# A change to a kernel

A Trainium2 kernel in raw Bass. Each change is traced through the code before it is run; then its result is given, and at the end why.

## The inputs

From the reference program:

~~~python
D_MODEL = 1024
BATCH = 1
SEQ = 512
DEPTH = 1
CHUNK = 64
MIX_WIDTH = D_MODEL
ATTN_WIDTH = MIX_WIDTH // 2
N_HEADS = 8
HEAD_DIM = ATTN_WIDTH // N_HEADS
POOL_WIDTH = MIX_WIDTH - ATTN_WIDTH
POOL_WINDOWS = (2, 4, 8, 16)
N_POOL_GROUPS = len(POOL_WINDOWS)
POOL_GROUP = POOL_WIDTH // N_POOL_GROUPS
IN_WIDTH = 3 * ATTN_WIDTH + N_HEADS + POOL_WIDTH
D_FF = -(-(8 * D_MODEL) // (3 * 256)) * 256
Q_BLOCK = 128
EPS = 1e-6
DEPTH_2 = 2
ROPE_THETA = 500000.0
NORM_EPS = 1e-6
N_MIXERS = 2
DA_HEADS = 8
DA_HEAD_DIM = D_MODEL // (2 * DA_HEADS)
DA_ROT = DA_HEAD_DIM // 4
MLA_HEADS = 16
MLA_Q_RANK = 384
MLA_KV_RANK = 256
MLA_NOPE = 64
MLA_ROPE = 32
MLA_V = 64
FFN_HIDDEN = 2816
CONV_WIDTH = 3
N_DA_LAYERS = (DEPTH_2 + N_MIXERS - 1) // N_MIXERS
N_MLA_LAYERS = DEPTH_2 // N_MIXERS
_drawn_inputs = setup_inputs
def setup_inputs(seed=0):
    out = dict(first_inputs(seed))
    for name, value in second_inputs(seed + 1).items():
        if name != "x":
            out[name + "_2"] = value
    return out
def setup_inputs(seed=0):
    import zlib
    import numpy as np
    out = dict(_drawn_inputs(seed))
    spreads = {}
    factors = {'attn_norm_g_2': 4.182,
     'ffn_norm_g_2': 6.633,
     'da_lam_q1_2': 8.0,
     'da_subln_g_2': 7.915,
     'mla_q_norm_g_2': 21.463,
     'mla_kv_norm_g_2': 23.728,
     'ffn_conv_b_2': 6.418,
     'final_norm_g_2': 32.286}
    for name, (base, spread) in spreads.items():
        noise = np.random.default_rng([zlib.crc32(name.encode()), seed]).standard_normal(out[name].shape)
        drawn = base * np.exp(spread * noise) if base else spread * noise
        out[name] = __import__('jax').numpy.asarray(drawn.astype(out[name].dtype))
    for name, factor in factors.items():
        out[name] = (out[name] * factor).astype(out[name].dtype)
    return out
~~~

## The kernel

This version passes the check below. Parts that the changes do not touch are left out, as marked.

~~~python
from contextlib import ExitStack
import concourse.bass as bass
from concourse import mybir
P = 128
S = 512
D = 1024
NF = 22
SLOT = 1024
FW = 528
EPS = 1e-6
PARTS = (range(0, 4), range(4, 8), range(8, 11))
BIG = float(2.0 ** 100)
# ... lines 13 to 17 left out
C_ID, C_MA, C_MC, C_ONE = 0, 128, 256, 384
C_SEL = 512
C_BASE = 520
# ... lines 21 to 23 left out
C_END = 778
V_N1, V_N2, V_FG, V_AN, V_FN, V_PS, V_QN, V_KN, V_SL, V_CV = 0, 8, 16, 24, 40, 56, 60, 63, 65, 66
V_END = 66 + 352
class Tok:
    def __init__(self, sem, val):
        self.sem, self.val = sem, val
class Eng:
    def __init__(self, sem):
        self.sem, self.n, self.q, self.seen = sem, 0, [], {}
    def wait(self, *toks):
        for t in toks:
            if isinstance(t, (list, tuple)):
                self.wait(*t)
            elif t is not None and self.seen.get(id(t.sem), 0) < t.val:
                self.seen[id(t.sem)] = t.val
                self.q.append(("w", t.sem, t.val))
    def do(self, fn, sig=True):
        self.q.append(("i", fn, sig))
        if sig:
            self.n += 1
            return Tok(self.sem, self.n)
        return None
    def run(self, e):
        for it in self.q:
            if it[0] == "w":
                e.wait_ge(it[1], it[2])
            elif it[0] == "d":
                it[1](e).then_inc(it[2], 16)
            elif it[2]:
                it[1](e).then_inc(self.sem, 1)
            else:
                it[1](e)
class Slot:
    def __init__(self, i):
        self.i, self.free, self.ready = i, [], []
class Slots:
    def __init__(self, n, wanted):
        self.fr = [Slot(i) for i in range(n)]
        self.wanted = wanted
    def get(self):
        while not self.fr:
            self.wanted()
        s = self.fr.pop(0)
        s.ready = []
        return s
    def put(self, s, *toks):
        s.free = list(toks)
        self.fr.append(s)
def build(nc, a, out):
    with ExitStack() as ctx:
        def sb(name, shape, dt):
            return ctx.enter_context(nc.sbuf_tensor(name, shape, dt))
        def sem(name):
            return ctx.enter_context(nc.semaphore(name))
        NT, NFS, NB, NRAW, NSP = 34, 9, 8, 2, 3
        XT = sb("XT", [P, 8, S], F32)
        RAW = sb("RAW", [P, NRAW, SLOT], F32)
        WH = sb("WH", [P, NSP, SLOT], F32R)
        WL = sb("WL", [P, NSP, SLOT], F32R)
        CN = sb("CN", [P, C_END], F32)
        RC = sb("RC", [P, 384], F32R)
        VEC = sb("VEC", [P, V_END], F32)
        TOK = sb("TOK", [P, 4, 672], F32)
        FS = sb("FS", [P, NFS, FW], F32)
        R = sb("R", [P, NT, S], F32R)
        KT = sb("KT", [P, 16, S], F32R)
        PT = sb("PT", [P, 2, 20 * P], F32R)
        KPE = sb("KPE", [P, 4, 32], F32)
        SM = sb("SM", [P, 640], F32)
        BK = [ctx.enter_context(nc.psum_tensor(f"bk{i}", [P, S], F32)) for i in range(NB)]
        s_pe, s_dve, s_act, s_pool = sem("s_pe"), sem("s_dve"), sem("s_act"), sem("s_pool")
        s_raw = [sem(f"s_raw{i}") for i in range(NRAW)]
        pe, dve, act, pool, sp = Eng(s_pe), Eng(s_dve), Eng(s_act), Eng(s_pool), Eng(None)
# ... lines 97 to 102 stand in the diff
                    later.pop(0)()
        def flush():
# ... lines 105 to 111 stand in the diff
                later.extend(x[n] for x in lists if n < len(x))
        tiles, fsl, banks = Slots(NT, wanted), Slots(NFS, wanted), Slots(NB, wanted)
        def dma(eng, dst, src, s, cnt):
            eng.q.append(("d", lambda e: e.dma_start(dst, src), s))
            return Tok(s, cnt + 16)
        smc = [0]
        def small(n):
            smc[0] += n
            return slice(smc[0] - n, smc[0])
        def cp(dst, src, scale=1.0):
            return act.do(lambda e: e.activation(dst, src, ACT.Copy, scale=scale))
        def fn(dst, src, f, scale=1.0, bias=0.0, accum=None):
            return act.do(lambda e: e.activation(dst, src, f, scale=scale, bias=bias, accum_out=accum)
                          if accum is not None else e.activation(dst, src, f, scale=scale, bias=bias))
        def tt(eng, dst, x, y, op):
            return eng.do(lambda e: e.tensor_tensor(dst, x, y, op))
        def ts(eng, dst, x, s1, s2, o0, o1=None):
            if o1 is None:
                return eng.do(lambda e: e.tensor_scalar(dst, x, s1, None, o0))
            return eng.do(lambda e: e.tensor_scalar(dst, x, s1, s2, o0, o1))
        def stt(dst, x, s, y, o0, o1):
            return dve.do(lambda e: e.scalar_tensor_tensor(out=dst, in0=x, scalar=s, in1=y, op0=o0, op1=o1))
        def mset(eng, dst, v):
            return eng.do(lambda e: e.memset(dst, v))
        def mm(dst, l, r, start, stop, sig=False):
            return pe.do(lambda e: e.matmul(dst, l, r, start=start, stop=stop), sig)
        def tr(dst, src, sig=False):
            return pe.do(lambda e: e.transpose(dst, src, CN[:, C_ID:C_ID + P]), sig)
# ... lines 140 to 211 left out
        def load(n):
            if n >= len(chunks):
                return
            nk, width, pieces = chunks[n]
            r = n % NRAW
            if n >= NRAW:
                sp.wait(split[n - NRAW])
            dst = RAW[:, r, 0:nk * width].rearrange("p (t c) -> p t c", c=width)
            for o, src in pieces:
                ld[n] = dma(sp, dst[:, :, o:o + src.shape[2]], src, s_raw[r], raw_cnt[r])
                raw_cnt[r] += 16
        def do_split(n):
            nk, width, _ = chunks[n]
# ... lines 225 to 234 left out
        def weights():
            n = at[0]
            at[0] += 1
            while n_split[0] < min(n + NSP, len(chunks)):
                do_split(n_split[0])
                n_split[0] += 1
            nk, width, _ = chunks[n]
            s = n % NSP
            pe.wait(split[n])
            v = [w[:, s, 0:nk * width].rearrange("p (t c) -> p t c", c=width) for w in (WH, WL)]
            return nk, v[0], v[1], n
        def three(dst, lh, ll, rh, rl, first, last, sig):
            mm(dst, lh, rh, first, False)
            mm(dst, lh, rl, False, False)
            return mm(dst, ll, rh, False, last, sig)
        def operand(pair, emit=pe):
            h, l = pair
            while h.ready is None or l.ready is None:
                wanted()
            emit.wait(h.ready, l.ready)
            return h, l
        def take_banks(n):
# ... lines 257 to 263 stand in the diff
                nk, wh, wl, n = weights()
                for m in range(nm):
                    if k == 0:
                        pe.wait(bk[m].free)
                    for j in range(nk):
                        xh, xl = operand(X[k + j])
                        last = k + j == nk_total - 1
                        done[m] = three(BK[bk[m].i][:, :], wh[:, j, m * P:m * P + P], wl[:, j, m * P:m * P + P],
# ... lines 272 to 278 stand in the diff
                later[0:0] = [st for m in range(nm) for st in evict(m0 + m, bk[m], done[m])]
            else:
                put_off(*[evict(m0 + m, bk[m], done[m]) for m in range(nm)])
        def gemm_t(X, nk_total, width, evict):
            bk = take_banks(4)
            k, done = 0, [None] * 4
            while k < nk_total:
                nk, wh, wl, n = weights()
                for t in range(4):
                    if k == 0:
                        pe.wait(bk[t].free)
                    for j in range(nk):
                        xh, xl = operand(X[k + j])
                        h, l = R[:, xh.i, t * P:t * P + P], R[:, xl.i, t * P:t * P + P]
                        dst = BK[bk[t].i][:, 0:width]
                        mm(dst, h, wh[:, j, :], k + j == 0, False)
                        mm(dst, l, wh[:, j, :], False, False)
                        done[t] = mm(dst, h, wl[:, j, :], False, k + j == nk_total - 1, j == nk - 1)
                    if t == 3:
                        used[n] = done[t]
                    pump(2)
# ... lines 300 to 303 left out
        def run(*gens):
            gens = [[g, n, 0] for g, n in gens]
            while gens:
                for gw in sorted(gens, key=lambda x: (x[2] + 1) / x[1]):
                    said = next(gw[0], "end")
                    if said == "end":
                        gens.remove(gw)
                    if said != WAIT:
                        gw[2] += 1
                        break
                else:
                    wanted()
        def put_hl(dst_h, dst_l, src, toks, scale=None, wfree=()):
            act.wait(toks, wfree)
            th = cp(dst_h, src, 1.0 if scale is None else scale)
            dve.wait(toks, th, wfree)
            hb = dst_h.bitcast(F32)
            if scale is None:
                tl = tt(dve, dst_l, src, hb, ALU.subtract)
            else:
                tl = stt(dst_l, src, scale, hb, ALU.mult, ALU.subtract)
            return th, tl
        def rstd(src, n, inv_d, toks):
# ... lines 327 to 330 left out
            first = t
# ... lines 332 to 355 left out
        class Norm:
# ... lines 357 to 367 left out
            def feed(self, f):
                src = XT[:, f, :]
                def halves():
                    if self.split:
                        h, l = self.X[f]
                        sc = self.cols[:, f:f + 1] if self.cols is not None else col(self.g + f)
                        th, tl = put_hl(R[:, h.i, :], R[:, l.i, :], src, xt_tok[f], sc, h.free + l.free)
                        h.ready, l.ready = [th], [tl]
                def square(w):
                    def go():
                        sc = 1.0 if w == 0 else self.sq_cols[:, f:f + 1]
                        act.wait(xt_tok[f])
                        s = fsl.get()
                        act.wait(s.free)
                        t = self.rd = fn(FS[:, s.i, 0:S], src, ACT.Square, scale=sc)
                        if self.acc[w] is None:
                            self.acc[w] = (s, t)
                            return
                        a_, last = self.acc[w]
                        pool.wait(last, t)
                        acc = FS[:, a_.i, 0:S]
                        t2 = tt(pool, acc, acc, FS[:, s.i, 0:S], ALU.add)
                        self.acc[w] = (a_, t2)
                        fsl.put(s, t2)
                    return go
                self.n += 1
                st = [halves, square(0)] + ([square(1)] if self.sq_cols is not None else [])
                return st
            def finish(self, delay=8):
# ... lines 397 to 408 left out
                def root():
# ... lines 410 to 412 left out
                    if r.scaled:
                        r.r8 = SM[:, small(4)]
                        dve.wait(r.tr)
                        r.tr = ts(dve, r.r8, r.r, 0.125, None, ALU.mult)
                def root2():
                    q = SM[:, small(8)]
                    dve.wait(r.tr)
# ... lines 420 to 431 left out
                def diag(src):
                    def go():
                        r.dg = fsl.get()
                        dve.wait(r.dg.free, r.tr)
# ... lines 436 to 450 left out
                nop = lambda: None
                st = [nop] * delay + [sums, nop, root]
                if r.sq_cols is not None:
                    st += [root2]
                if r.bcast:
                    st += [diag((lambda: r.r1) if r.sq_cols is not None else (lambda: r.r)), nop, nop, over]
                later.extend(st)
            def free_x(self, *toks):
                for h, l in self.X:
                    tiles.put(h, *toks)
                    tiles.put(l, *toks)
        xt_tok = [[] for _ in range(8)]
        def add_x(nxt=None):
            def ev(m, bk, tok):
                def add():
                    dve.wait(tok, xt_tok[m])
                    t = tt(dve, XT[:, m, :], BK[bk.i][:, :], XT[:, m, :], ALU.add)
                    xt_tok[m] = [t]
                    banks.put(bk, t)
                return [add] + (nxt.feed(m) if nxt else [])
            return ev
        def last_used():
# ... lines 473 to 494 stand in the diff
               [a[n].rearrange("l (t p) -> (l t) p", p=P) for n in
                ("attn_norm_g_2", "ffn_norm_g_2", "pool_scale", "mla_q_norm_g_2", "mla_kv_norm_g_2", "da_subln_g_2")]
        cnt, r0 = 0, 0
        for v in svec:
# ... lines 499 to 504 stand in the diff
                dst = FS[:, stg[1].i, (2 * l + half) * P:(2 * l + half + 1) * P]
                srcs = [cw[l, 2 * half], cw[l, 1] if half == 0 else cb[l]]
                for n in (0, 1):
# ... lines 508 to 517 stand in the diff
            for hh in range(4):
                lo = 64 if hh % 2 == 0 else 0
                for x in range(2):
                    ap = KT[lo:lo + 64, s * 8 + hh * 2 + x, :].bitcast(F32)
                    tz = mset(pool, ap, 0.0)
                    pool.wait(tz)
# ... lines 524 to 560 stand in the diff
            b = banks.get()
            pe.wait(b.free)
            vb = BK[b.i]
            for n in range(4):
                tv = pe.do(lambda e, n=n: e.transpose(vb[:, 88 * n:88 * n + 88], FS[0:88, stg[1].i, n * P:n * P + P],
                                                      CN[0:88, C_ID:C_ID + 88]), n == 3)
            act.wait(tv)
# ... lines 568 to 575 stand in the diff
        ST = SM[:, small(STN * 8)]
        kset = [0]
        def turn_heads(c0, width, n, ready, dst):
            box = Group()
            def up():
                box.b = banks.get()
                pe.wait(box.b.free, ready())
                for t in range(4):
                    src = TOK[:, t, c0 + n * width:c0 + (n + 1) * width]
                    box.tm = tr(BK[box.b.i][0:width, t * P:t * P + P], src, t == 3)
                tokw["free"] = [box.tm]
# ... lines 587 to 589 left out
        def q_tiles(rows, Q):
            def dst(n, bank, tm):
                h, l = Q[n]
                th, tl = put_hl(R[0:rows, h.i, :], R[0:rows, l.i, :], bank[0:rows, :], [tm], None, h.free + l.free)
                h.ready, l.ready = [th], [tl]
                return th, tl
            return dst
        def k_tiles(base):
            def dst(n, bank, tm):
                res = []
# ... lines 600 to 625 left out
        def attention(groups, kind, lag):
# ... lines 627 to 632 left out
            def scores(G, bank, q, kidx, i, ck):
                nk = (i + 1) * P
                qh, ql = q
                pe.wait(bank.free, qh.ready, ql.ready, kready[kidx], kready[kidx + 1])
# ... lines 637 to 641 left out
                if ck is not None:
                    pe.wait(ck.ready, G.cq.ready)
                    mm(dst[:, 0:nk], R[:, G.cq.i, sl], R[:, ck.i, 0:nk], False, False)
                return mm(dst[:, nk - P:nk], idr, mask, False, True, True)
            def stage1(u):
                G, h, i = units[u]
                nk = (i + 1) * P
                L = live[u] = Group()
                L.st = u % STN * 8
                L.p, L.tp = [], []
                ck = None
                if kind == "fg":
                    if i == 0:
                        ck = tiles.get()
                        act.wait(ck.free, G.cktok)
                        ck.ready = [cp(R[:, ck.i, :], G.ck, CN[:, C_SEL + G.h0 + h:C_SEL + G.h0 + h + 1])]
                        G.ckh = ck
                    ck = G.ckh
                for c in range(2 if kind == "da" else 1):
# ... lines 661 to 668 left out
                    nm = ST[:, L.st + c:L.st + c + 1]
# ... lines 670 to 674 left out
                    te = fn(FS[:, p.i, 0:nk], BK[b.i][:, 0:nk], ACT.Exp, bias=nm, accum=z)
# ... lines 676 to 684 left out
            def norm(u):
                G, h, i = units[u]
                nk = (i + 1) * P
                L = live[u]
# ... lines 689 to 706 left out
            def turn(u):
                G, h, i = units[u]
                odd = h % 2
                nk = (i + 1) * P
                L = live.pop(u)
# ... lines 712 to 717 left out
                src = BK[b.i][:, 0:nk].rearrange("p (j c) -> p j c", c=P)
# ... lines 719 to 723 left out
            def values(G, h):
# ... lines 725 to 733 left out
                O = BK[b.i]
# ... lines 735 to 746 left out
                if kind == "da":
# ... lines 748 to 753 left out
                    def sums():
# ... lines 755 to 759 left out
                        r, tr_tok, first = rstd(BK[b2.i][:, 0:4], 4, 1.0 / P, tm)
# ... lines 761 to 779 left out
                    post.extend([sums, nop, scaled])
                else:
                    p0 = 64 * (h % 2)
                    r_ = slice(p0, p0 + 64)
                    th, tl = put_hl(R[r_, oh.i, :], R[r_, ol.i, :], O[r_, :], [tm], None, oh.free + ol.free)
                    banks.put(b, th, tl)
                    oh.ready.append(th)
                    ol.ready.append(tl)
                    finished(G, h)
            def finished(G, h):
                if h < nh - 1:
                    return
                G.done = True
                for i in range(8):
                    kfree[G.kbase + i] = [Tok(pe.sem, pe.n)]
                for h_, l_ in G.V:
                    tiles.put(h_, Tok(pe.sem, pe.n))
                    tiles.put(l_, Tok(pe.sem, pe.n))
            n = len(units)
            lag_v = lag + 2
            u = 0
# ... lines 801 to 807 stand in the diff
                v = u - lag_v
                if v >= 0 and v % 4 == 3 and v < n:
                    while len(tiles.fr) < 2:
                        yield WAIT
                    values(*units[v][:2])
                    yield
                elif post:
                    post.pop(0)()
                if 1 <= u < n + 1:
                    norm(u - 1)
                if lag <= u < n + lag:
                    turn(u - lag)
                    yield
                if u >= n:
                    pump()
                u += 1
        def v_tiles():
            return [(tiles.get(), tiles.get()) for _ in range(2)]
        def evict_v(G, t, src, tm, r, view):
# ... lines 827 to 840 left out
        def turned(G):
# ... lines 842 to 844 left out
        def qkv_group(G, g, N, kind, last, before=None, between=None):
            new_group(G)
            def ev_qk(t, bk, tm):
                def go():
                    bank = BK[bk.i]
                    act.wait(tm, tokw["free"], N.tr)
                    cp(TOK[:, t, 0:256], bank[:, 0:256], N.r8[:, t:t + 1])
                    G.tt = cp(TOK[:, t, 256:512], bank[:, 256:512], N.r[:, t:t + 1])
                    banks.put(bk, G.tt)
                return [go]
            yield from gemm_t(N.X, 8, 512, ev_qk)
            while (before and not before.done) or len(tiles.fr) < 4:
                yield WAIT
            G.Q = [(tiles.get(), tiles.get()) for _ in range(2)]
            def turn_in():
                if kind == "da":
                    v = TOK[:, :, 0:512].rearrange("p t (h c) -> p t h c", c=64)
                    cs, sn = (CN[:, o:o + 32].rearrange("p (t c) -> p t c", c=8).unsqueeze(2).to_broadcast([P, 4, 8, 8])
                              for o in (C_CDA, C_SDA))
                    t1, t2 = (TOK[:, :, o:o + 64].rearrange("p t (h c) -> p t h c", c=8) for o in (512, 576))
                    G.tq = [rope(v[:, :, :, 0:8], v[:, :, :, 8:16], cs, sn, t1, t2, [G.tt])]
                else:
                    G.tq = [G.tt]
            later.append(turn_in)
            later.extend([nop] * (10 if kind == "da" else 2))
            steps = [turn_heads(0, P, n, lambda: G.tq, q_tiles(P, G.Q)) for n in (0, 1)]
            steps += [turn_heads(256, P, n, lambda: G.tq, k_tiles(G.kbase)) for n in (0, 1)]
            for x in steps:
                later.extend([x[0], nop, x[1], nop])
            later.append(turned(G))
            extra = kind == "fg" and g == 0
            def ev_v(t, bk, tm):
                def go():
                    bank = BK[bk.i]
                    res = list(evict_v(G, t, bank[:, 0:256], tm, N.r, False))
                    if extra:
                        act.wait(tm, res)
                        res.append(cp(G.flog[:, t * 8:t * 8 + 8], bank[:, 256:264], N.r[:, t:t + 1]))
                        G.tflog = res[-1]
                    banks.put(bk, *res)
                return [go]
            if extra:
                G.flog = SM[:, small(32)]
            if between:
                yield from between
            yield from gemm_v(N.X, 8, 264 if extra else 256, ev_v, G, N.X if last else ())
        def gemm_v(X, nk, width, ev, G, spent=(), first=True):
            keep = []
            def hold(t, bk, tm):
                keep.append((t, bk, tm))
                return [nop]
            yield from gemm_t(X, nk, width, hold)
            for h, l in spent:
                tiles.put(h, last_used())
                tiles.put(l, last_used())
            while len(tiles.fr) < 4:
                yield WAIT
            G.V = v_tiles()
            if first:
                later[0:0] = [st for k in keep for st in ev(*k)]
# ... lines 905 to 955 stand in the diff
            w = 2 << m
            q = Group()
            def scaled():
                q.u = u = fsl.get()
                dve.wait(u.free, tm, N.tb)
                q.tu = tt(dve, FS[:, u.i, 16:FW], BK[bk.i][:, :], N.bc, ALU.mult)
                banks.put(bk, q.tu)
                pool.wait(u.free)
                q.tz = mset(pool, FS[:, u.i, 0:16], 0.0)
            def windows():
# ... lines 966 to 970 left out
                for s in range(m + 1):
                    nx = bufs[s % 2]
                    lo = 2 * sh - 1
                    t = tt(pool, FS[:, nx.i, lo:FW], FS[:, cur.i, lo:FW], FS[:, cur.i, lo - sh:FW - sh], ALU.add)
# ... lines 975 to 992 left out
        def mix():
            nk, wh, wl, n = weights()
            for m in range(4):
# ... lines 996 to 998 left out
                tm = three(BK[b.i][:, :], wh[:, m, :], wl[:, m, :], R[:, h.i, :], R[:, l.i, :], True, True, True)
                used[n] = tm
                tiles.put(h, tm)
                tiles.put(l, tm)
                oh, ol = tiles.get(), tiles.get()
                th, tl = put_hl(R[:, oh.i, :], R[:, ol.i, :], BK[b.i][:, :], [tm], col(V_PS + m), oh.free + ol.free)
                banks.put(b, th, tl)
                oh.ready, ol.ready = [th], [tl]
                MX.append((oh, ol))
                yield
        def pool_part():
            yield from qkv_group(A1, 1, N, "fg", False)
            yield from gemm_f(N.X, 8, 4, ev_pool)
            N.free_x(last_used())
            for _ in range(4):
                h, l = tiles.get(), tiles.get()
                h.ready = l.ready = None
                PO.append((h, l))
            later.append(lambda: fsl.put(N.b, Tok(dve.sem, dve.n)))
            while not A0.done:
                yield WAIT
# ... lines 1020 to 1029 stand in the diff
        NEXT = []
        def ffn(N, value, nxt):
            for part in range(len(PARTS)):
                Gt = []
                for fb in PARTS[part]:
                    yield from gemm_f(N.X, 8, 4, value(fb, {}, N, Gt))
                if part == len(PARTS) - 1:
                    N.free_x(last_used())
                    later.append(lambda: fsl.put(N.b, Tok(dve.sem, dve.n)))
                    nx = nxt()
                    NEXT[:] = [nx]
                    yield from residual(Gt, len(Gt), nx)
                else:
                    yield from residual(Gt, len(Gt))
        def glu_steps(m, keep, box, Gt):
            if m < 2:
                keep[m] = box
                def go():
                    ap = FS[:, box.s.i, 0:S]
# ... lines 1049 to 1068 left out
        def value_plain(fb, keep, N, Gt):
            def ev(m, bk, tm):
                box = Group()
                def scaled():
                    box.s = fsl.get()
                    dve.wait(tm, N.tb, box.s.free)
# ... lines 1075 to 1078 left out
        def value_conv(layer):
            def value(fb, keep, N, Gt):
                def ev(m, bk, tm):
                    ct = V_CV + layer * 176 + (0 if m < 2 else 22) + 2 * fb + m % 2
                    box = Group()
                    def scaled():
                        box.u, box.s = fsl.get(), fsl.get()
                        dve.wait(tm, N.tb, box.u.free)
                        box.t = tt(dve, FS[:, box.u.i, 0:S], BK[bk.i][:, :], N.bc, ALU.mult)
                        banks.put(bk, box.t)
                    def tap2():
                        act.wait(box.t, box.s.free)
                        box.t = fn(FS[:, box.s.i, 0:S], FS[:, box.u.i, 0:S], ACT.Identity, scale=col(ct + 88),
                                   bias=col(ct + 132))
# ... lines 1093 to 1105 left out
        dve.wait(tvec)
# ... lines 1107 to 1109 left out
        N = NEXT[0]
        def settle(f):
            def go():
                dve.wait(N.tb, N.rd, xt_tok[f])
# ... lines 1114 to 1117 left out
        later.extend([settle(f) for f in range(8)])
        lam_s = fsl.get()
        sp.wait(lam_s.free)
        for n, nm in enumerate(("da_lam_q1_2", "da_lam_k1_2", "da_lam_q2_2", "da_lam_k2_2")):
# ... lines 1122 to 1125 left out
        def lam_sums():
# ... lines 1127 to 1134 left out
            t = fn(ls[:, 0:2], ls[:, 0:2], ACT.Exp)
            dve.wait(t)
            t = tt(dve, ls[:, 2:3], ls[:, 1:2], ls[:, 0:1], ALU.subtract)
            dve.wait(t)
            tnl = ts(dve, ls[:, 3:4], ls[:, 2:3], -0.2, None, ALU.add)
            tsg = ts(dve, subg, col(V_SL), 0.8, None, ALU.mult)
            act.wait(tsg)
            dve.wait(tnl)
        later.append(lam_sums)
        Gs = [Group() for _ in range(4)]
        for G in Gs:
            G.nlam, G.subg = ls[:, 3:4], subg
        def seq_da():
            for g in range(1, 4):
                yield from qkv_group(Gs[g], g, N, "da", g == 3, Gs[g - 2] if g > 1 else None,
                                     residual(Gs[0].O, 2) if g == 2 else None)
            for g in (1, 2):
                while not Gs[g].done:
# ... lines 1153 to 1159 stand in the diff
        NM = NEXT[0]
        def ev_lat(c0, w):
            def ev(t, bk, tm):
                def go():
                    act.wait(tm, tokw["free"], NM.tr)
                    NM.tl = cp(TOK[:, t, c0:c0 + w], BK[bk.i][:, 0:w], NM.r[:, t:t + 1])
                    banks.put(bk, NM.tl)
                return [go]
            return ev
        ssq = SM[:, small(8)]
        CX = [(tiles.get(), tiles.get()) for _ in range(5)]
        for h, l in CX:
            h.ready = l.ready = None
        lat = Group()
        def turn_lat(f):
            box = Group()
# ... lines 1176 to 1223 left out
        Gs = [Group() for _ in range(4)]
        def mla_group(G, g, before=None):
            new_group(G)
            def ev_q(t, bk, tm):
                def go():
                    act.wait(tm, tokw["free"])
# ... lines 1230 to 1245 left out
            def ev_kv(t, bk, tm):
                bv = BK[bk.i][:, :].rearrange("p (h c) -> p h c", c=128)
                def keys():
                    act.wait(tm, tokw["free"])
                    tv_ = TOK[:, t, 0:384].rearrange("p (h c) -> p h c", c=96)
                    G.tt = cp(tv_[:, :, 0:64], bv[:, :, 0:64], lat.rkv[:, t:t + 1])
                    if t == 3:
                        pool.wait(tokw["free"], lat.tkpe)
                        for h in range(4):
                            G.tk = pool.do(lambda e, h=h: e.tensor_copy(TOK[:, :, h * 96 + 64:h * 96 + 96],
                                                                        KPE[:, :, :]))
                def vals():
                    banks.put(bk, G.tt, *evict_v(G, t, bv[:, :, 64:128], tm, lat.rkv, True))
                return [keys, vals]
            while before and not before.done:
                yield WAIT
            if g == 2:
                yield from residual(before.O, 2)
            yield from gemm_v(CX[3:5], 2, 512, ev_kv, G, CX if g == 3 else (), False)
            later.append(nop)
            for n in range(4):
                later.extend(turn_heads(0, 96, n, lambda: [G.tk, G.tt], k_tiles96(G.kbase)))
            later.append(turned(G))
            yield
        def seq_mla():
            for g in range(1, 4):
                yield from mla_group(Gs[g], g, Gs[g - 2] if g > 1 else None)
            for g in (1, 2):
                while not Gs[g].done:
# ... lines 1275 to 1281 stand in the diff
        assert at[0] == len(chunks)
        NL = NEXT[0]
        gb = [fsl.get(), fsl.get()]
        sp.wait(gb[0].free, gb[1].free)
        for c in (0, 1):
            tgb = dma(sp, FS[:, gb[c].i, 0:S], a["final_norm_g_2"][512 * c:512 * c + 512].partition_broadcast(P), s_fin, 16 * c)
        outs = []
        dve.wait(tgb)
        flush()
        dve.wait(NL.tr)
        for t in range(4):
            for c in (0, 1):
                b = banks.get()
                pe.wait(b.free, [xt_tok[4 * c + f] for f in range(4)])
                for f in range(4):
                    tm = tr(BK[b.i][:, f * P:f * P + P], XT[:, 4 * c + f, t * P:t * P + P], f == 3)
                o = fsl.get()
                dve.wait(tm, o.free)
                to = stt(FS[:, o.i, 0:S], BK[b.i][:, :], NL.r[:, t:t + 1], FS[:, gb[c].i, 0:S], ALU.mult, ALU.mult)
                banks.put(b, to)
                sp.wait(to)
# ... lines 1303 to 1305 left out
        sp.wait(outs)
# ... lines 1307 to 1326 left out
def shape_constants():
# ... lines 1328 to 1348 left out
    tri = (p[:, None] <= np.arange(S)[None, :]).astype(f)
# ... lines 1350 to 1366 left out
~~~

## The check

Each version is built for the chip and then run in the instruction-level simulator with its race detector on. The run must end, and the outputs must be finite and agree with the reference within bounds. A version can fail by a data race, a semaphore race, a deadlock, NaN or inf, wrong values, a read of memory that it has not written, or a refusal by the build. The simulator fills memory that was never written with NaN and refuses most reads of bytes that still belong to an earlier tile.

## Change 1, to the kernel above

~~~diff
--- before.py
+++ after.py
@@ -97,6 +97,8 @@
         later = []
         class Group:
             done = turned = False
+            gated = True
+            tflog = None
         def pump(n=1):
             for _ in range(n):
                 if later:
@@ -105,7 +107,7 @@
             while later:
                 later.pop(0)()
         def wanted():
-            assert later, "nothing left that frees a slot"
+            assert later, "nothing"
             pump()
         def put_off(*lists):
             for n in range(max(len(x) for x in lists)):
@@ -257,7 +259,7 @@
             while len(banks.fr) <= n:
                 wanted()
             return [banks.get() for _ in range(n)]
-        def gemm_f(X, nk_total, nm, evict, m0=0, first=False):
+        def gemm_f(X, nk_total, nm, evict, m0=0, first=False, rate=2):
             bk = take_banks(nm)
             k, done = 0, [None] * nm
             while k < nk_total:
@@ -272,7 +274,7 @@
                                         R[:, xh.i, :], R[:, xl.i, :], k + j == 0, last, j == nk - 1)
                     if m == nm - 1:
                         used[n] = done[m]
-                    pump(2)
+                    pump(rate)
                     yield
                 k += nk
             if first:
@@ -473,22 +475,25 @@
             return used[at[0] - 1]
         def residual(O, nk, nxt=None):
             for c in (0, 1):
-                yield from gemm_f(O, nk, 4, add_x(nxt), m0=4 * c, first=not nxt)
+                yield from gemm_f(O, nk, 4, add_x(nxt), m0=4 * c, first=not nxt, rate=4 if nk > 4 and c == 0 else 2)
             for h, l in O:
                 tiles.put(h, last_used())
                 tiles.put(l, last_used())
             if nxt:
                 nxt.finish()
-        s_x = [sem(f"s_x{i}") for i in range(4)]
-        s_cv, s_cn, s_st, s_tri, s_lm, s_c, s_fin = sem("s_cv"), sem("s_cn"), sem("s_st"), sem("s_tri"), sem("s_lm"), sem("s_c"), sem("s_fin")
+        s_x = [sem(f"s_x{i}") for i in range(8)]
+        s_id, s_cv, s_cn, s_st, s_tri, s_lm, s_c, s_fin = sem("s_id"), sem("s_cv"), sem("s_cn"), sem("s_st"), sem("s_tri"), sem("s_lm"), sem("s_c"), sem("s_fin")
         s_out = [sem(f"s_out{i}") for i in range(8)]
         x2d = a["x"][0]
-        tx = []
+        tid = dma(act, CN[:, 0:P], a["cst"][:, 0:P], s_id, 0)
+        tx = [[], []]
         xs2 = [fsl.get() for _ in range(4)]
         for t in range(4):
-            dma(sp, TOK[:, t, 0:512], x2d[t * P:t * P + P, 0:512], s_x[t], 0)
-            tx.append([dma(sp, FS[:, xs2[t].i, 0:512], x2d[t * P:t * P + P, 512:1024], s_x[t], 16)])
-        tcn = dma(act, CN[:, :], a["cst"], s_cn, 0)
+            tx[0].append(dma(sp, TOK[:, t, 0:512], x2d[t * P:t * P + P, 0:512], s_x[t], 0))
+        load(0)
+        for t in range(4):
+            tx[1].append(dma(sp, FS[:, xs2[t].i, 0:512], x2d[t * P:t * P + P, 512:1024], s_x[4 + t], 0))
+        load(1)
         stg = [fsl.get() for _ in range(2)]
         svec = [a[n].rearrange("l (t p) -> (l t) p", p=P) for n in
                 ("norm1_g", "norm2_g")] + [a["final_g"].rearrange("(t p) -> t p", p=P)] + \
@@ -499,6 +504,7 @@
             dma(act, FS[r0:r0 + v.shape[0], stg[0].i, 0:P], v, s_st, cnt)
             cnt, r0 = cnt + 16, r0 + v.shape[0]
         tst, cnt = Tok(s_st, cnt), 0
+        tcn = dma(act, CN[:, P:C_END], a["cst"][:, P:C_END], s_cn, 0)
         cw, cb = a["ffn_conv_w_2"], a["ffn_conv_b_2"]
         for l in (0, 1):
             for half in (0, 1):
@@ -508,10 +514,6 @@
                     dma(act, dst[44 * n:44 * n + 44, :], srcs[n].rearrange("(t p) -> t p", p=P), s_cv, cnt)
                     cnt += 16
         tcv = Tok(s_cv, cnt)
-        for n in range(NRAW):
-            load(n)
-        act.wait(tcn)
-        trc = cp(RC[:, :], CN[:, 0:384])
         idr, mac, mch = RC[:, 0:P], RC[:, P:2 * P], RC[:, 2 * P:3 * P]
         tz = None
         for s in range(2):
@@ -524,37 +526,60 @@
         kfree = [[tz] for _ in range(16)]
         kready = [[] for _ in range(16)]
         N = Norm(g=V_N1, scaled=True)
-        pe.wait(tst, tcn)
-        b = banks.get()
-        vb = BK[b.i]
-        tv = pe.do(lambda e: e.transpose(vb[:, 0:66], FS[0:66, stg[0].i, 0:P], CN[0:66, C_ID:C_ID + 66]))
-        act.wait(tv)
-        tvec = cp(VEC[:, 0:66], vb[:, 0:66])
-        banks.put(b, tvec)
-        fsl.put(stg[0], tvec)
-        dve.wait(tvec, tcn, trc)
-        pe.wait(trc)
-        pool.wait(tcn)
-        for c in (0, 1):
+        def x_in(c, f):
+            b = banks.get()
+            pe.wait(b.free)
+            for t in range(4):
+                pe.wait(tx[c][t])
+                src = TOK[:, t, f * P:f * P + P] if c == 0 else FS[:, xs2[t].i, f * P:f * P + P]
+                tm = tr(BK[b.i][:, t * P:t * P + P], src, t == 3)
+            n = 4 * c + f
+            if f % 2:
+                act.wait(tm)
+                tc = cp(XT[:, n, :], BK[b.i][:, :])
+            else:
+                dve.wait(tm)
+                tc = dve.do(lambda e, d=XT[:, n, :], b=BK[b.i][:, :]: e.tensor_copy(d, b))
+            xt_tok[n] = [tc]
+            banks.put(b, tc)
+            if c == 1 and f == 3:
+                for x in xs2:
+                    fsl.put(x, tm)
+            return tm
+        pe.wait(tid)
+        for f in range(4):
+            tm = x_in(0, f)
+            if f == 1:
+                pe.wait(tst)
+                b = banks.get()
+                vb = BK[b.i]
+                tv = pe.do(lambda e: e.transpose(vb[:, 0:66], FS[0:66, stg[0].i, 0:P], CN[0:66, C_ID:C_ID + 66]))
+                act.wait(tv)
+                tvec = cp(VEC[:, 0:66], vb[:, 0:66])
+                banks.put(b, tvec)
+                fsl.put(stg[0], tvec)
+                for e in (dve, act, pool):
+                    e.wait(tvec)
+        tokw = {"free": [tm]}
+        for f in range(4):
+            N.feed(f)[0]()
+        def x_second():
             for f in range(4):
-                b = banks.get()
-                pe.wait(b.free)
-                for t in range(4):
-                    pe.wait(tx[t])
-                    src = TOK[:, t, f * P:f * P + P] if c == 0 else FS[:, xs2[t].i, f * P:f * P + P]
-                    tm = tr(BK[b.i][:, t * P:t * P + P], src, t == 3)
-                dve.wait(tm)
-                tc = dve.do(lambda e, d=XT[:, 4 * c + f, :], b=BK[b.i][:, :]: e.tensor_copy(d, b))
-                xt_tok[4 * c + f] = [tc]
-                banks.put(b, tc)
-                put_off(N.feed(4 * c + f)[:1])
-                if f or c:
-                    pump()
-            if c == 0:
-                tokw = {"free": [tm]}
-        for x in xs2:
-            fsl.put(x, tm)
-        for f in range(8):
+                x_in(1, f)
+                N.feed(4 + f)[0]()
+                later.extend(N.feed(4 + f)[1:])
+                if f == 3:
+                    later.append(conv_vectors)
+                    N.finish(4)
+                yield
+        def ready_constants():
+            act.wait(tcn, tid)
+            trc = cp(RC[:, :], CN[:, 0:384])
+            pe.wait(tcn, trc)
+            for e in (dve, pool):
+                e.wait(tcn, tid)
+        later.append(ready_constants)
+        for f in range(4):
             later.extend(N.feed(f)[1:])
         def conv_vectors():
             pe.wait(tcv)
@@ -568,8 +593,6 @@
             t = cp(VEC[:, V_CV:V_END], vb[:, 0:352])
             banks.put(b, t)
             fsl.put(stg[1], t)
-        later.append(conv_vectors)
-        N.finish(4)
         nop = lambda: None
         ptfree, pttok = [[], []], [[], []]
         STN = 8
@@ -801,7 +824,7 @@
             while u < n + lag_v or post:
                 if u < n:
                     G = units[u][0]
-                    while not G.turned or (kind == "fg" and not tiles.fr):
+                    while not (G.turned and G.gated) or (kind == "fg" and not tiles.fr):
                         yield WAIT
                     stage1(u)
                     yield
@@ -905,51 +928,63 @@
             else:
                 put_off(*[ev(*k) for k in keep])
         A0, A1 = Group(), Group()
-        run((qkv_group(A0, 0, N, "fg", False), 1))
-        flush()
-        tri = fsl.get()
-        sp.wait(tri.free)
-        ttri = dma(sp, FS[:, tri.i, 0:S], a["tri"], s_tri, 0)
+        A0.gated = False
+        run((x_second(), 5), (qkv_group(A0, 0, N, "fg", False), 8))
+        FG = Group()
+        FG.tri = fsl.get()
+        sp.wait(FG.tri.free)
+        ttri = dma(sp, FS[:, FG.tri.i, 0:S], a["tri"], s_tri, 0)
         bf = SM[:, small(8)]
         tbf = dma(sp, bf, a["b_forget"][0].partition_broadcast(P), s_c, 0)
         z, e1, lf = (SM[:, small(32)] for _ in range(3))
         bfb = bf.unsqueeze(1).to_broadcast([P, 4, 8])
         v3 = lambda ap: ap.rearrange("p (t h) -> p t h", h=8)
-        dve.wait(A0.tflog, tbf)
-        t = tt(dve, v3(z), v3(A0.flog), bfb, ALU.add)
-        dve.wait(t)
-        t = stt(e1, z, -1.0, z, ALU.mult, ALU.max)
-        act.wait(t)
-        t = fn(e1, e1, ACT.Exp, scale=-1.0)
-        act.wait(t)
-        t = fn(e1, e1, ACT.Ln, bias=1.0)
-        dve.wait(t)
-        t = stt(lf, z, 0.0, e1, ALU.min, ALU.subtract)
-        b = banks.get()
-        pe.wait(b.free, t, ttri)
-        for k in range(4):
-            tm = mm(BK[b.i][0:8, k * P:S], lf[:, 8 * k:8 * k + 8], FS[:, tri.i, 0:S - k * P], k == 0, k == 3, k == 3)
-        fsl.put(tri, tm)
-        chl, cll = tiles.get(), tiles.get()
-        th, tl = put_hl(R[0:8, chl.i, :], R[0:8, cll.i, :], BK[b.i][0:8, :], [tm], None, chl.free + cll.free)
-        banks.put(b, th, tl)
-        cqf, ckf = fsl.get(), fsl.get()
-        dve.wait(cqf.free, ckf.free)
-        tcq = ts(dve, FS[:, cqf.i, 0:S], XT[:, 0, :], 0.0, CN[:, C_BASE:C_BASE + 1], ALU.mult, ALU.add)
-        tck = ts(dve, FS[:, ckf.i, 0:S], XT[:, 0, :], 0.0, CN[:, C_BASE + 1:C_BASE + 2], ALU.mult, ALU.add)
-        sp.wait(th, tl, tcq, tck)
-        cnt = 16
-        for (r0, src), dst in (((0, chl), cqf), ((1, cll), cqf), ((2, chl), ckf), ((3, cll), ckf)):
-            tdc = dma(sp, FS[r0:29 + r0:4, dst.i, 0:S], R[0:8, src.i, :].bitcast(F32), s_c, cnt)
-            cnt += 16
-        tiles.put(chl, tdc)
-        tiles.put(cll, tdc)
-        cq = tiles.get()
-        act.wait(tdc, cq.free)
-        cq.ready = [cp(R[:, cq.i, :], FS[:, cqf.i, 0:S])]
-        fsl.put(cqf, cq.ready[0])
-        for G, g in ((A0, 0), (A1, 1)):
-            G.cq, G.ck, G.cktok, G.h0 = cq, FS[:, ckf.i, 0:S], [tdc], 4 * g
+        def gate_in():
+            dve.wait(A0.tflog, tbf)
+            t = tt(dve, v3(z), v3(A0.flog), bfb, ALU.add)
+            dve.wait(t)
+            t = stt(e1, z, -1.0, z, ALU.mult, ALU.max)
+            act.wait(t)
+            t = fn(e1, e1, ACT.Exp, scale=-1.0)
+            act.wait(t)
+            FG.te = fn(e1, e1, ACT.Ln, bias=1.0)
+        def gate_log():
+            dve.wait(FG.te)
+            FG.tlf = stt(lf, z, 0.0, e1, ALU.min, ALU.subtract)
+        def gate_sum():
+            b = FG.b = banks.get()
+            pe.wait(b.free, FG.tlf, ttri)
+            for k in range(4):
+                tm = mm(BK[b.i][0:8, k * P:S], lf[:, 8 * k:8 * k + 8], FS[:, FG.tri.i, 0:S - k * P], k == 0, k == 3, k == 3)
+            fsl.put(FG.tri, tm)
+            chl, cll = FG.c = tiles.get(), tiles.get()
+            FG.th, FG.tl = put_hl(R[0:8, chl.i, :], R[0:8, cll.i, :], BK[b.i][0:8, :], [tm], None, chl.free + cll.free)
+            banks.put(b, FG.th, FG.tl)
+        def gate_rows():
+            chl, cll = FG.c
+            FG.cqf, FG.ckf = cqf, ckf = fsl.get(), fsl.get()
+            dve.wait(cqf.free, ckf.free, xt_tok[0])
+            tcq = ts(dve, FS[:, cqf.i, 0:S], XT[:, 0, :], 0.0, CN[:, C_BASE:C_BASE + 1], ALU.mult, ALU.add)
+            tck = ts(dve, FS[:, ckf.i, 0:S], XT[:, 0, :], 0.0, CN[:, C_BASE + 1:C_BASE + 2], ALU.mult, ALU.add)
+            sp.wait(FG.th, FG.tl, tcq, tck)
+            cnt = 16
+            for (r0, src), dst in (((0, chl), cqf), ((1, cll), cqf), ((2, chl), ckf), ((3, cll), ckf)):
+                FG.tdc = dma(sp, FS[r0:29 + r0:4, dst.i, 0:S], R[0:8, src.i, :].bitcast(F32), s_c, cnt)
+                cnt += 16
+            tiles.put(chl, FG.tdc)
+            tiles.put(cll, FG.tdc)
+        def gate_done():
+            cq = FG.cq = tiles.get()
+            act.wait(FG.tdc, cq.free)
+            cq.ready = [cp(R[:, cq.i, :], FS[:, FG.cqf.i, 0:S])]
+            fsl.put(FG.cqf, cq.ready[0])
+            for G, g in ((A0, 0), (A1, 1)):
+                G.cq, G.ck, G.cktok, G.h0 = cq, FS[:, FG.ckf.i, 0:S], [FG.tdc], 4 * g
+            A0.gated = True
+        while A0.tflog is None:
+            pump()
+        gate_in()
+        later[0:0] = [nop, nop, gate_log, nop, nop, gate_sum, nop, nop, gate_rows] + [nop] * 8 + [gate_done]
         PO = []
         stp = {}
         def ev_pool(m, bk, tm):
@@ -1020,10 +1055,9 @@
             yield from residual(A0.O, 2)
             yield from mix()
             yield from residual(MX, 4)
-        flush()
         run((attention([A0, A1], "fg", 2), 72), (pool_part(), 24 + 16 + 8 + 4 + 16))
-        fsl.put(ckf, Tok(act.sem, act.n))
-        tiles.put(cq, Tok(pe.sem, pe.n))
+        fsl.put(FG.ckf, Tok(act.sem, act.n))
+        tiles.put(FG.cq, Tok(pe.sem, pe.n))
         flush()
         N = Norm(g=V_N2)
         run((residual(A1.O, 2, N), 1))
@@ -1153,7 +1187,7 @@
                     yield WAIT
                 yield from residual(Gs[g].O, 2)
         run((qkv_group(Gs[0], 0, N, "da", False), 1))
-        run((attention(Gs, "da", 2), 72), (seq_da(), 96))
+        run((attention(Gs, "da", 3), 72), (seq_da(), 96))
         N2 = Norm(g=V_FN)
         run((residual(Gs[3].O, 2, N2), 1))
         run((ffn(N2, value_conv(0), lambda: Norm(g=V_AN + 8, bc=False)), 1))
@@ -1275,7 +1309,7 @@
                     yield WAIT
                 yield from residual(Gs[g].O, 2)
         run((mla_group(Gs[0], 0), 1))
-        run((attention(Gs, "mla", 3), 144), (seq_mla(), 60))
+        run((attention(Gs, "mla", 4), 144), (seq_mla(), 60))
         N4 = Norm(g=V_FN + 8)
         run((residual(Gs[3].O, 2, N4), 1))
         run((ffn(N4, value_conv(1), lambda: Norm(split=False, bc=False)), 1))
~~~

### Trace

1. Hunks in order.
 - `Group` gains `gated = True` and `tflog = None`. An assert text is shortened.
 - `gemm_f` gains `rate`. `residual` passes 4 when `nk > 4 and c == 0`.
 - `s_x` grows to 8 semaphores and `s_id` is new. CN is loaded as columns 0:128 (`tid`) and 128:778 (`tcn`). `tx` becomes two lists, and `load(0)` and `load(1)` move between the x loads.
 - The early RC copy and its waits are removed.
 - `x_in`, `x_second` and `ready_constants` replace the input loop. Odd tiles of XT are now copied by ScalarE. `conv_vectors` and `N.finish(4)` move into `x_second`.
 - `attention` also waits for `G.gated`.
 - The forget gate becomes the steps `gate_in` to `gate_done`, all but `gate_in` deferred, and two `flush()` calls disappear.
 - The lag goes 2 to 3 for "da" and 3 to 4 for "mla".

2. Input semaphores. Each `s_x[i]` now has one DMA, count 0, token 16, so no wait can be met by a neighbour's partial increments. `pe.wait(tx[c][t])` precedes each transpose and `pe.wait(tid)` covers CN[:, 0:128]. The vector transpose uses CN[0:66, 0:66], inside the `tid` part, after `pe.wait(tst)`. It closes.

3. Who now waits for `tcn`? `ready_constants` is the first entry in `later`. It makes ScalarE wait for both tokens, copies RC from CN[:, 0:384], and makes TensorE wait for `tcn, trc` and VectorE and GpSimd for `tcn, tid`. `sums` (ones) and `diag` enter `later` behind it, and the first `pump(2)` of the first `gemm_t` runs it. The column scales of `halves` come from VEC, covered by `e.wait(tvec)` on dve, act and pool. It closes.

4. Banks. `x_in(0,0)` and `x_in(0,1)` take banks 0 and 1, the vector transpose takes 2 with an empty `free`, and the last two take 3 and 4. The list is then 5,6,7,0,1,2,3,4, so `take_banks(4)` takes 5,6,7,0 and `pe.wait(bk[t].free)` covers bank 0. `x_second` rotates through the rest with `pe.wait(b.free)`. It closes.

5. Is XT tile 4 ready before the first GEMM needs it? Weights of width 512 in a slot of 1024 give nk = 2, so k = 4 begins at the ninth step, key 9/8 = 1.125. `x_second` has keys 0.2, 0.4, 0.6, 0.8 and ends at 1.0. Tiles 4 to 7 are fed by 0.8. It closes. TOK is overwritten by `ev_qk` only after `tokw["free"]`, the last c = 0 transpose; the Trainium skill's TensorE page says matmuls complete in program order, so that token covers the earlier transposes.

6. FS slots at the start: xs2 takes 0-3 and stg takes 4-5, leaving 6,7,8 and then 4. The squares need one accumulator and one temporary. `x_in(1,3)` returns xs2 with TensorE's token. It closes.

7. The forget gate. The evictions of the values GEMM are
`res.append(cp(G.flog[:, t * 8:t * 8 + 8], bank[:, 256:264], N.r[:, t:t + 1]))`
`G.tflog = res[-1]`
This runs once per t, for t = 0, 1, 2, 3, each writing 8 of the 32 columns. `gemm_v` places them with `later[0:0] = [st for k in keep for st in ev(*k)]` and then ends, with no pump after it. At the end of `run`, then, `later` begins go(0), go(1), go(2), go(3).

8. The old code called `flush()` here, so all four had been emitted before VectorE's read. The new code has
`while A0.tflog is None: pump()`
First trip: `tflog` is None from the class, and `pump()` runs go(0), which writes flog[:, 0:8] and sets `tflog`. Second test: `tflog` is not None and the loop stops. Do the other three run anyway? Only if a `get()` inside `evict_v` called `wanted()`; its lines 827 to 840 are left out. The V tiles were already taken by `G.V = v_tiles()`, and the printed FS holders leave slots free, so nothing printed suggests it.

9. `gate_in()` is called at once, outside `later`:
`dve.wait(A0.tflog, tbf)`
`t = tt(dve, v3(z), v3(A0.flog), bfb, ALU.add)`
The view covers [P, 4, 8], all 32 columns. Columns 8 to 31 come from `small(32)`, which never hands out a column twice, and their only writer is go(1) to go(3), still in `later`.

10. Is it a race or a plain unwritten read? The same `gate_in` queues `act.wait(t)` on ScalarE for VectorE's `stt`, then Exp, another wait and Ln. go(1), go(2) and go(3) put their `cp` calls behind these in the same ScalarE queue. VectorE's `stt` itself waits for the `tt`. So the three copies are ordered strictly after the read. No schedule lets them come first, and the conflicting pair is ordered by semaphores, only the wrong way round. The read meets 24 columns that still hold NaN. No cycle forms, because VectorE waits only for go(0) and a DMA.

11. Where it goes: z[:, 8:32] is NaN for every partition. `e1` is computed from z, and `lf` is min(z, 0) minus `e1`. `gate_sum` multiplies all of `lf` by the triangle into PSUM, which spreads it over the cumulative gates of later tokens. From there it reaches chl, cll, the rows of cqf and ckf, and every "fg" score. The first non-finite value is already the output of the VectorE add.

12. Remaining gate steps. `gate_rows` adds `xt_tok[0]` to its wait, and the s_c counts go 16, 32, 48, 64, 80 with the final token waited for. `gate_done` sets `gated` while attention yields WAIT, and `A1` gets its `cq` in the same step. They close.

13. The "da" lag. `lag_v` = 5 with 8 units a group. The last values step of group g-2 is at u = 8(g-1)-1+5 = 8g-4, and its three `post` entries run at 8g-3, 8g-2 and 8g-1. If `finished` is called from `scaled` (lines 761 to 779 left out), `done` is set just before attention blocks at u = 8g. It fits exactly. Probability slots: 2 + 2 + 1 + 1 = 6 of 9 if `norm` frees one (lines left out). "mla" has 16 units a group and holds 5 slots. ST has 8 sets. No cycle is shown.

14. `rate=4` only drains `later` faster in the same order. It closes.

15. Weighing: one fault is met early and on every schedule, the test of `tflog` that is satisfied after t = 0. It is an ordered read of 24 never-written SM columns, so neither a race nor a hang is expected. Since such memory is filled with NaN, the forecast is NaN appearing at the gate's first VectorE add; a report naming the unwritten read is the nearest alternative.

Verdict before the run: it produces NaN or inf (chance of passing: 6 in 100).

### Result

The version read memory that it had not written, or went out of bounds.

~~~text
RuntimeError: Attempt to read data for sbuf tensor SM (id: 19) accessed memory that's partially uninitialized
~~~

## Trying a fix

Steps 7 to 10 found it: the partially uninitialized SM tensor (id 19) is `A0.flog`, 8 of whose 32 columns are written when `tflog` ends the loop. `tflog` must mean that t = 3 was emitted; setting it there keeps the deferral without a flush.

~~~diff
--- before.py
+++ after.py
@@ -904,5 +904,6 @@
                         act.wait(tm, res)
                         res.append(cp(G.flog[:, t * 8:t * 8 + 8], bank[:, 256:264], N.r[:, t:t + 1]))
-                        G.tflog = res[-1]
+                        if t == 3:
+                            G.tflog = res[-1]
                     banks.put(bk, *res)
                 return [go]
~~~

The loop now pumps go(0) to go(3), in the order `gemm_v` placed them, before `gate_in` is queued. The last ScalarE token counts all four copies, so the add reads 32 written columns; no cycle arises, since none of the copies needs the gate. Slots and SM space are unchanged. The risk is a fault that the early stop hid, most likely in the deferred gate steps, the early input waits or the longer "da" and "mla" lags. Chance of passing: 77 in 100.

The patched version passed the check.

The pass confirms that emitting all four evictions before the gate cures the fault; the patched version was not run on a chip. No wait is added: the wait that stood there now takes the token of the last of the four gate copies, and the deferral stays. The first try equates SM with `A0.flog`: `SM = sb("SM", [P, 640], F32)` is the whole tensor, and `small(32)` hands out 32 of its columns. Pumping in the caller until all four evictions have been emitted would serve too.

## Why change 1 failed

The deciding rule, that a read needs its bytes written first, comes from the message and the statement of the check. Before the change the same assignment was harmless, because `flush()` after the first `run` emitted all four evictions. ScalarE is strict FIFO by the Trainium skill's PSUM page, so the last token covers the earlier copies. A chip would use leftover SBUF bytes for tokens from 128 on (not run).

The trace in hindsight. Steps 7 to 10 decided it and hold. Step 15 expected "NaN appearing at the gate's first VectorE add", while the simulator refused the read itself, the alternative that the step named second.

Step 1 is loose in saying that `load(0)` and `load(1)` move between the x loads: only `load(0)` stands between them, and `load(1)` follows the second four. Nothing in the failure turns on it. Step 11 is false in "every "fg" score". The matmul for k = 1 writes from column 128, so columns 0:128 get only `lf[:, 0:8]`, and the scores of block i = 0 stay finite; blocks 1 to 3 are hit.

Step 8 left a doubt over a `get()` in the omitted `evict_v`; the message fits none having emitted all the rest. Steps 5 and 13 rest partly on left-out lines. The pass of the patched version supports their verdicts in the simulator only.

To carry over. When a full drain of deferred steps is replaced by a loop that waits for a flag, check that the flag cannot end the loop before every writer that the next read needs has been emitted, and that the read's wait covers them all.
